# A change to a kernel

A Trainium2 kernel in Tile for eight cores. Each change is traced through the code before it is run; then its result is given, and at the end why.

## The inputs

From the reference program:

~~~python
D_MODEL = 1024
BATCH = 1
SEQ = 1024
DEPTH = 1
CHUNK = 64
N_META = 16
SWA_HEADS = 8
SWA_KV_HEADS = 2
SWA_HEAD_DIM = 64
SWA_WINDOW = 128
SWA_WIN_CHUNKS = SWA_WINDOW // CHUNK
MLA_HEADS = 4
MLA_NOPE = 128
MLA_ROPE = 64
MLA_V = 128
MLA_Q_LORA = 256
MLA_KV_LORA = 128
MLA_Q_BLOCK = 128
ROPE_BASE = 10000.0
REL_BUCKETS = 32
REL_MAX_DIST = 128
D_FF = 2816
EPS = 1e-6
NEG_INF = -1e30
SWA_Q_W = SWA_HEADS * SWA_HEAD_DIM
SWA_KV_W = SWA_KV_HEADS * SWA_HEAD_DIM
D_IN = SWA_Q_W + 2 * SWA_KV_W + MLA_Q_LORA + MLA_KV_LORA + MLA_ROPE
D_MIX_OUT = SWA_Q_W + MLA_HEADS * MLA_V
kernel_name = "hymba_swa_sink_mla_macaron"
_drawn_inputs = setup_float32
def setup_float32(seed: int = 0) -> dict:
    key = jax.random.key(0)
    ks = jax.random.split(key, 22)
    def nrm(k, shape, scale):
        return jax.random.normal(k, shape, jnp.float32) * scale
    def gain(k, shape):
        return 1.0 + 0.1 * jax.random.normal(k, shape, jnp.float32)
    return {
        "x": nrm(ks[0], (BATCH, SEQ, D_MODEL), 1.0),
        "meta_tokens": nrm(ks[1], (N_META, D_MODEL), 1.0),
        "g_ffn1": gain(ks[2], (DEPTH, D_MODEL)),
        "w1_gate": nrm(ks[3], (DEPTH, D_MODEL, D_FF), D_MODEL ** -0.5),
        "w1_up": nrm(ks[4], (DEPTH, D_MODEL, D_FF), D_MODEL ** -0.5),
        "w1_down": nrm(ks[5], (DEPTH, D_FF, D_MODEL), D_FF ** -0.5),
        "g_mix": gain(ks[6], (DEPTH, D_MODEL)),
        "w_in": nrm(ks[7], (DEPTH, D_MODEL, D_IN), D_MODEL ** -0.5),
        "sinks": nrm(ks[8], (DEPTH, SWA_HEADS), 1.0),
        "rel_bias": nrm(ks[9], (REL_BUCKETS, SWA_HEADS), 0.5),
        "g_q_lora": gain(ks[10], (DEPTH, MLA_Q_LORA)),
        "w_uq": nrm(ks[11], (DEPTH, MLA_Q_LORA, MLA_HEADS, MLA_NOPE + MLA_ROPE), MLA_Q_LORA ** -0.5),
        "g_kv_lora": gain(ks[12], (DEPTH, MLA_KV_LORA)),
        "w_uk": nrm(ks[13], (DEPTH, MLA_KV_LORA, MLA_HEADS, MLA_NOPE), MLA_KV_LORA ** -0.5),
        "w_uv": nrm(ks[14], (DEPTH, MLA_KV_LORA, MLA_HEADS, MLA_V), MLA_KV_LORA ** -0.5),
        "w_o": nrm(ks[15], (DEPTH, D_MIX_OUT, D_MODEL), D_MIX_OUT ** -0.5),
        "g_ffn2": gain(ks[16], (DEPTH, D_MODEL)),
        "w2_gate": nrm(ks[17], (DEPTH, D_MODEL, D_FF), D_MODEL ** -0.5),
        "w2_up": nrm(ks[18], (DEPTH, D_MODEL, D_FF), D_MODEL ** -0.5),
        "w2_down": nrm(ks[19], (DEPTH, D_FF, D_MODEL), D_FF ** -0.5),
        "g_final": gain(ks[20], (D_MODEL,)),
    }
def setup_float32(seed=0):
    import zlib
    import numpy as np
    out = dict(_drawn_inputs(seed))
    spreads = {}
    factors = {'sinks': 41.743, 'g_q_lora': 6.547, 'g_kv_lora': 4.594, 'rel_bias': 4.46, 'g_ffn2': 4.307}
    for name, (base, spread) in spreads.items():
        noise = np.random.default_rng([zlib.crc32(name.encode()), seed]).standard_normal(out[name].shape)
        drawn = base * np.exp(spread * noise) if base else spread * noise
        out[name] = __import__('jax').numpy.asarray(drawn.astype(out[name].dtype))
    for name, factor in factors.items():
        out[name] = (out[name] * factor).astype(out[name].dtype)
    return out
def setup_inputs():
    return {k: jnp.asarray(v).astype(jnp.bfloat16) for k, v in setup_float32(0).items()}
~~~

## The kernel

This version passes the check below. Parts that the changes do not touch are left out, as marked.

~~~python
import math
import ml_dtypes
import numpy as np
import concourse.bass as bass
import concourse.tile as tile
from concourse import mybir
from concourse.libnrt import PhysicalAddress, get_dma_mask_from_physical, logical_to_physical_core_id
BF = mybir.dt.bfloat16
F32 = mybir.dt.float32
F16 = mybir.dt.float16
ALU = mybir.AluOpType
ACTF = mybir.ActivationFunctionType
# ... lines 13 to 17 left out
NK = 1040
NB = 208
UW = 464
BIG = 60000.0
def input_shard_spec():
    return {
        "x": (None, PAIR, None),
        "meta_tokens": (PAIR, None),
        "w1_gate": (None, None, "hbm"),
        "w1_up": (None, None, "hbm"),
        "w1_down": (None, "hbm", None),
        "w2_gate": (None, None, "hbm"),
        "w2_up": (None, None, "hbm"),
# ... lines 31 to 36 left out
def _tables():
    inv = (np.float32(10000.0) ** (-np.arange(0, 64, 2, dtype=np.float32) / np.float32(64))).astype(np.float32)
    cs = np.zeros((8, 128, 130), np.float32)
    onehot = np.zeros((8, 32, UW), np.float32)
    bmask = np.zeros((8, 128, NB), np.float32)
    kmask = np.zeros((8, 2, NK), np.float32)
    for c in range(8):
# ... lines 44 to 46 left out
        cs[c] = np.concatenate([cos, cos, -sin, sin], axis=0)
# ... lines 48 to 61 left out
    return cs, onehot, bmask, kmask
def kernel(tc: tile.TileContext, ins: dict, outs: list) -> None:
    nc = tc.nc
    out = outs[0]
    cs_np, oh_np, bm_np, km_np = _tables()
    d_cs = nc.inline_tensor(cs_np, name="t_cs")
    d_oh = nc.inline_tensor(oh_np.astype(NPBF), name="t_oh")
    d_bm = nc.inline_tensor(bm_np.astype(NPBF), name="t_bm")
    d_km = nc.inline_tensor(km_np.astype(np.float16), name="t_km")
    d_id = nc.inline_tensor(np.eye(128).astype(NPBF), name="t_id")
    d_rev = nc.inline_tensor(np.eye(128)[::-1].copy().astype(NPBF), name="t_rev")
    ind = np.zeros((2, 512), np.float32)
    ind[0] = (np.arange(512) % 128 < 64)
# ... lines 75 to 80 stand in the diff
    with (
        tc.sbuf_pool(name="sb", bufs=1) as sb,
        tc.sbuf_pool(name="wk", bufs=2) as wk,
    ):
        def T(name, shape, dt=BF, tag=None):
            return sb.tile(shape, dt, name=name, tag=tag or name)
        ld = nc.sync.dma_start
        x2, mt = ins["x"][0], ins["meta_tokens"]
        xA, xB = T("xA", [128, 1024]), T("xB", [128, 1024])
        ident = T("ident", [128, 128])
        xm = T("xm", [4, 1024])
        g1b = T("g1b", [128, 8])
        tc.keep_in_program_order(nc.scalar.preload_act_table_set("natural_log_exp_and_others"))
# ... lines 94 to 106 stand in the diff
            for i in chunks:
                j0, w = GCH[i]
                for src, nm in ((wgate, "g"), (wup, "u")):
                    t = sb.tile([128, 8, w * 128], BF, name=f"w{n}{nm}{i}", tag=f"w{nm}{i}")
                    pat = "(p k) f -> p k f" if n == 1 else "(k p) f -> p k f"
                    ds.append(ld(t[:], src[0].rearrange(pat, k=8)[:, :, j0 * 128 : (j0 + w) * 128]))
                    ts[nm, i] = t
            return ts, ds
        def load_d(n, wdown):
            d, ds = [], []
            for i, (j0, w) in enumerate(DCH):
                t = sb.tile([128, w, 1024], BF, name=f"w{n}d{i}", tag=f"wd{i}")
                ds.append(ld(t[:], wdown[0, j0 * 128 : (j0 + w) * 128, :].rearrange("(j p) d -> p j d", p=128)))
                d.append(t)
            return d, ds
        def gpick(ts, nm, j):
            for i, (j0, w) in enumerate(GCH):
                if j0 <= j < j0 + w:
                    return ts[nm, i][:, :, (j - j0) * 128 : (j - j0 + 1) * 128]
        def dpick(ts, j):
            for t, (j0, w) in zip(ts, DCH):
                if j0 <= j < j0 + w:
                    return t[:, j - j0, :]
        relb, oh, bm = T("relb", [32, 8]), T("oh", [32, UW]), T("bm", [128, NB])
        gpid = nc.gpsimd.partition_id()
        def per_core(eng, t, d, p):
            eng.dma_start(t, d[:, :, :][bass.ds(p, 1)].rearrange("o p f -> (o p) f"))
# ... lines 134 to 141 stand in the diff
        xmo = T("xmo", [2, 1024])
        ld(xmo[:], mt[bass.ds(half * 2, 2), :])
        w1d, _ = load_d(1, ins["w1_down"])
        cs = T("cs", [128, 130], F32)
        per_core(nc.sync, cs[:], d_cs, pid)
        krx = T("krx", [66, NK], F16)
        per_core(nc.sync, krx[64:66], d_km, pid)
        qx = T("qx", [66, 512], F16)
        ld(qx[64:66], d_ind[:, :])
        fold = T("fold", [128, 128], F16)
        ld(fold[:], d_fold[:, :])
        rev = T("rev", [128, 128])
        ld(rev[:], d_rev[:, :])
        gb = T("gb", [128, 19])
        with nc.allow_non_contiguous_dma("small gains"):
            ld(gb[:, 0:8], ins["g_mix"][0].rearrange("(m p) -> p m", p=128))
            ld(gb[:, 8:16], ins["g_ffn2"][0].rearrange("(m p) -> p m", p=128))
            ld(gb[:, 16:18], ins["g_q_lora"][0].rearrange("(m p) -> p m", p=128))
            ld(gb[:, 18:19], ins["g_kv_lora"][0].rearrange("(m p) -> p m", p=128))
        win = T("win", [128, 8, 1216])
# ... lines 162 to 184 stand in the diff
        n2r = n2[:, 1]
        r2 = T("r2", [128, 1024])
        GROUP = [list(range(8))]
        def pair_send(cc, dst, src, sem):
            for arm in tc.SwitchCoreId([mybir.EngineType.Pool], n=128):
                me = arm.pa.phys
                pa = PhysicalAddress.from_phys(me ^ 1)
                cc.remote_dma(
                    dst, src, remote_sem=sem, pid=pa.pnc, routing_id=pa.rid,
                    dma_engine_mask=get_dma_mask_from_physical(me, me ^ 1),
# ... lines 195 to 204 stand in the diff
                return pool.tile(shape, dt, name=name, tag=tag, **kw)
            def rstd(r, ss, n):
                nc.scalar.activation(r, ss, ACTF.Ln, bias=epst[0 : ss.shape[0]], scale=1.0 / n)
# ... lines 208 to 271 stand in the diff
                    nc.tensor.matmul(pd[:], dpick(w1d, j)[:, m * 128 : (m + 1) * 128], hT[:, j, 130:260], start=j == 0, stop=j == 10)
                if m % 2:
                    nc.scalar.activation(s1[:, m, :], pd[:], ACTF.Copy, scale=0.5)
# ... lines 275 to 280 stand in the diff
            xmT = T("xmT", [128, 8, 2], F32)
            nc.vector.tensor_copy(xmT[:], pt[:])
# ... lines 283 to 370 stand in the diff
            psA_cm.__exit__(None, None, None)
        psS_cm = tc.psum_pool(name="psS", bufs=4, reuse_waits="tile")
        psS = psS_cm.__enter__()
        def t_tile(name, shape, dt=F32):
            return bank(psS, name, shape, dt, tag="t")
        def sc_tile(name, shape=[128, 2, 512]):
            return bank(psS, name, shape, F32, tag="sc", bufs=2)
        qa = T("qa", [128, 8, 128])
        nc.gpsimd.memset(qa[:], 0.0)
        rs8 = T("rs8", [128, 128], F32)
        nc.gpsimd.tensor_scalar(rs8[:], rs1[:, 0:128], 0.125, None, ALU.mult)
        vx, cm = T("vx", [128, 128]), T("cm", [128, 128], F16)
# ... lines 383 to 386 left out
        cqg, cqs = T("cqg", [128, 2, 128], F16), T("cqs", [128, 2, 128])
        qn, qt, ql = T("qn", [128, 4, 128], F16), T("qt", [128, 4, 128], F16), T("ql", [128, 4, 128], F16)
        rq, csq2 = T("rq", [128, 128], F32), T("csq2", [128, 128], F32)
        ckvR = ckvT[:].rearrange("p (r f) -> p r f", r=8)
        krR = krx[:].rearrange("p (r f) -> p r f", r=8)
        scale = 192.0 ** -0.5
        mixq, mix = T("mixq", [128, 1024]), T("mix", [128, 8, 128], tag="xmo")
        mx8, nm8, sm8, es8, ri8 = (T(n, [128, 8], F32) for n in ("mx8", "nm8", "sm8", "es8", "ri8"))
        psw = [T("psw%d" % a, [128, 4, 256], tag=("s1", "xown")[a]) for a in range(2)]
        for a in range(2):
            nc.gpsimd.memset(psw[a][:, :, NB:256], 0.0)
        ckv = T("ckv", [128, 9, 128], F16)
        pTs = [T("pTs%d" % a, [128, 4, 2, 128], tag=("sq1", "wkr")[a]) for a in range(2)]
        nmx, nms, sm, ri, mm = (T(n, [128, 4], F32) for n in ("nmx", "nms", "sm", "ri", "mm"))
        msb = T("msb", [128, 4, 16], F32)
        pm, pTm, ols = {}, {}, {}
        def proj2(name, c0, parts):
            p = t_tile(name, [128, 128])
            for i, n in enumerate(parts):
                for k in range(8):
                    nc.tensor.matmul(p[:], win[:, k, c0 : c0 + 128], n[:, k, 0:128], start=i + k == 0, stop=k == 7 and i == len(parts) - 1)
# ... lines 408 to 414 stand in the diff
        def swa_q(t):
            p = proj2("pqa", t * 128, (n1T,))
            nc.vector.tensor_tensor(qa[0:64, t, :], p[0:64], rs8[0:64], ALU.mult)
            nc.vector.tensor_tensor(qa[64:128, t + 4, :], p[64:128], rs8[64:128], ALU.mult)
        def q_norm():
            pqs = t_tile("pqs", [128, 128])
            for t in range(2):
                nc.tensor.matmul(pqs[:], ones[:], cqs[:, t, :], start=t == 0, stop=t == 1)
            rstd(rq[:], pqs[:], 256)
            nc.gpsimd.tensor_tensor(csq2[:], cs[:, 0:128], rq[:], ALU.mult)
        def q_nope():
            pn = t_tile("pn", [128, 4, 128])
            for h in range(4):
                for t in range(2):
                    nc.tensor.matmul(pn[:, h, :], wuq[:, t, h, 0:128], cqg[:, t, :], start=t == 0, stop=t == 1)
            nc.scalar.copy(qn[:], pn[:])
        def q_rope():
# ... lines 432 to 435 left out
            nc.vector.tensor_tensor(qt[:], pr[:], csq2[:].unsqueeze(1).to_broadcast([128, 4, 128]), ALU.mult)
        def q_latent():
            pl = t_tile("pl", [128, 4, 128])
            for h in range(4):
                nc.tensor.matmul(pl[:, h, :], wukT[:, h, :], qn[:, h, :], start=True, stop=True)
            nc.vector.tensor_tensor(ql[:], pl[:], rq[:].unsqueeze(1).to_broadcast([128, 4, 128]), ALU.mult)
        def q_fold():
            pqf = t_tile("pqf", [128, 512])
            nc.tensor.matmul(pqf[:], fold[:], qt[:].rearrange("p h q -> p (h q)"), start=True, stop=True)
            nc.scalar.copy(qx[0:64], pqf[0:64])
        def gathered():
            prev = (vpid + 7) % 8
            pv = kvall[:, bass.ds(prev, 1), :]
            nc.vector.tensor_copy(kband[:, 128:192], pv[:, 0, 0:64])
            nc.vector.tensor_copy(kband[:, 192:208].rearrange("p (r f) -> p r f", f=2), kvall[:, :, 64:66])
            nc.vector.tensor_copy(vx[:, 0:64], pv[:, 0, 66:130])
            nc.vector.tensor_copy(vx[:, 64:80].rearrange("p (r f) -> p r f", f=2), kvall[:, :, 130:132])
            nc.vector.tensor_copy(cm[:, 0:16].rearrange("p (r f) -> p r f", f=2), ckvR[:, :, 128:130])
        swt = {}
        def swa_scores(a):
            sc = sc_tile("sw").rearrange("p a (b c) -> p (a b) c", b=2)
            swt[a] = sc
            for i in range(4):
                nc.tensor.matmul(sc[:, i, 0:NB], rev[:], bias[:, 4 * a + i, :], start=True, stop=False)
                nc.tensor.matmul(sc[:, i, 0:NB], qa[:, 4 * a + i, :], kband[:], start=False, stop=True)
        def swa_exp(a):
            sc, c = swt[a], slice(4 * a, 4 * a + 4)
            nc.vector.tensor_reduce(mx8[:, c], sc[:, :, 0:NB], AX.X, ALU.max)
            nc.vector.tensor_tensor(mx8[:, c], mx8[:, c], snk[:, c], ALU.max)
            nc.vector.tensor_scalar(nm8[:, c], mx8[:, c], -1.0, None, ALU.mult)
            nc.gpsimd.tensor_tensor(es8[:, c], snk[:, c], nm8[:, c], ALU.add)
            for i in range(4):
                h = 4 * a + i
                nc.scalar.activation(psw[a][:, i, 0:NB], sc[:, i, 0:NB], ACTF.Exp, bias=nm8[:, h : h + 1])
            nc.scalar.activation(es8[:, c], es8[:, c], ACTF.Exp)
        def swa_turn(a):
            pt = t_tile("pts", [128, 4, 2, 128], BF)
            for i in range(4):
                for b in range(2):
                    nc.tensor.transpose(pt[:, i, b, :], psw[a][:, i, b * 128 : (b + 1) * 128], ident[:])
            nc.scalar.copy(pTs[a][:], pt[:])
        def swa_values(a):
# ... lines 478 to 482 left out
            nc.vector.tensor_tensor(sm8[:, c], pos[:, :, 64], es8[:, c], ALU.add)
            nc.vector.reciprocal(ri8[:, c], sm8[:, c])
            nc.vector.tensor_tensor(mixq[:, a * 256 : (a + 1) * 256].rearrange("p (h d) -> p h d", h=4), pos[:, :, 0:64],
                                    ri8[:, c].unsqueeze(2).to_broadcast([128, 4, 64]), ALU.mult)
        def swa_mix():
            pt = t_tile("ptmx", [128, 4, 128], BF)
            for k in range(4):
                nc.tensor.transpose(pt[:, k, :], mixq[:, k * 128 : (k + 1) * 128], ident[:])
            nc.vector.tensor_copy(mix[:, 0:4, :], pt[:])
        def turn_v():
            pt = t_tile("ptv", [128, 2, 128], BF)
            nc.tensor.transpose(pt[:, 0, :], vband[:, 0:128], ident[:])
            nc.tensor.transpose(pt[:, 1, :], vx[:], ident[:])
            nc.scalar.copy(vT[:, :, :, 0:64], pt[:].rearrange("p b (a d) -> p b a d", a=2))
        def turn_ckv():
            pt = t_tile("ptc", [128, 8, 128], F16)
            for i in range(8):
                nc.tensor.transpose(pt[:, i, :], ckvR[:, i, 0:128], identh[:])
            nc.vector.tensor_copy(ckv[:, 0:8, :], pt[:])
            pt = t_tile("ptc9", [128, 128], F16)
            nc.tensor.transpose(pt[:], cm[:], identh[:])
            nc.vector.tensor_copy(ckv[:, 8, :], pt[:])
        def mla_meta():
            pt = t_tile("ptms", [128, 4, 16])
            for h in range(4):
                o = pt[:, h, :].rearrange("p (r f) -> p r f", f=2)
                nc.tensor.matmul(o, ql[:, h, :], ckvR[:, :, 128:130], start=True, stop=False)
                nc.tensor.matmul(o, qx[:, h * 128 : (h + 1) * 128], krR[:, :, 128:130], start=False, stop=True)
            nc.vector.tensor_copy(msb[:], pt[:])
            nc.vector.tensor_reduce(mm[:], msb[:], AX.X, ALU.max)
        def mla_scores(h):
            sc = sc_tile("sc")
            hs = slice(h, h + 1)
# ... lines 516 to 519 left out
            nc.vector.tensor_reduce(nmx[:, hs], sc[:], AX.XY, ALU.max)
            nc.vector.tensor_scalar(nms[:, hs], nmx[:, hs], mm[:, hs], -scale, ALU.max, ALU.mult)
            p = T("p%d" % (h % 2), [128, 1152], F16)
            pm[h] = p
            nc.gpsimd.memset(p[:, NK:1152], 0.0)
            nc.scalar.activation(p[:, 1024:NK], msb[:, h, :], ACTF.Exp, bias=nms[:, hs], scale=scale)
            nc.scalar.activation(p[:, 0:1024].rearrange("p (a b) -> p a b", a=2), sc[:], ACTF.Exp, bias=nms[:, hs], scale=scale, accum_out=sm[:, hs])
        def mla_turn(h):
            p, hs = pm[h], slice(h, h + 1)
            pT = wk.tile([128, 9, 128], F16, name="pT", tag="pT")
            pTm[h] = pT
            pt = t_tile("ptp", [128, 8, 128], F16)
            for i in range(8):
                nc.tensor.transpose(pt[:, i, :], p[:, i * 128 : (i + 1) * 128], identh[:])
            p9 = t_tile("p9", [128, 128], F16)
            nc.tensor.transpose(p9[:], p[:, 1024:1152], identh[:])
            nc.vector.tensor_copy(pT[:, 0:8, :], pt[:])
            nc.vector.tensor_copy(pT[:, 8, :], p9[:])
            s2m = wk.tile([128, 1], F32, name="s2m", tag="s2m")
            nc.vector.tensor_reduce(s2m[:], p[:, 1024:NK], AX.X, ALU.add)
            nc.vector.tensor_tensor(sm[:, hs], sm[:, hs], s2m[:], ALU.add)
            nc.vector.reciprocal(ri[:, hs], sm[:, hs])
        def mla_values(h):
# ... lines 543 to 545 left out
            ols[h] = wk.tile([128, 128], BF, name="ol", tag="ol")
            nc.scalar.copy(ols[h][:], po[:])
        def mla_up(h):
            pu = t_tile("puv", [128, 128])
            nc.tensor.matmul(pu[:], ols[h][:], wuv[:, h, :], start=True, stop=True)
            nc.scalar.activation(mixq[:, 512 + h * 128 : 640 + h * 128], pu[:], ACTF.Copy, scale=ri[:, h : h + 1])
        def mla_mix(h):
            pt = t_tile("ptm2", [128, 128], BF)
            nc.tensor.transpose(pt[:], mixq[:, 512 + h * 128 : 640 + h * 128], ident[:])
            nc.vector.tensor_copy(mix[:, 4 + h, :], pt[:])
        pwo = []
        def wo_add(k, c):
            nc.tensor.matmul(pwo[c][:], mix[:, k, :], wo[:, k, c * 512 : (c + 1) * 512], start=k == 0, stop=k == 7)
        def residual(c):
# ... lines 560 to 566 stand in the diff
            swa_q(0)
            swa_q(1)
            q_norm()
            q_nope()
            swa_q(2)
            swa_q(3)
            q_rope()
            q_latent()
# ... lines 575 to 579 left out
        with tc.collective(replica_groups=GROUP, shared_outs=[n2r, r2[:], yall[:]], sems=9) as cc:
            s_n2, s_r2, *s_y = cc.sems
            with tc.manual_schedule(engines=ORDERED):
# ... lines 583 to 600 left out
                pwo.append(sc_tile("pwo0", [128, 512]))
# ... lines 602 to 612 left out
                pwo.append(sc_tile("pwo1", [128, 512]))
# ... lines 614 to 628 left out
            h2b = T("h2b", [128, 1024], tag="xB")
            nc.vector.tensor_copy(h2b[:, 0:512], pwo[0][:])
            nc.scalar.copy(h2b[:, 512:1024], pwo[1][:])
            ss2, r3 = T("ss2", [128, 2], F32), T("r3", [128, 1], F32)
            for c in range(2):
                j2 = wk.tile([128, 512], BF, name="j2", tag="jA")
                nc.scalar.activation(j2[:], h2b[:, c * 512 : (c + 1) * 512], ACTF.Square, accum_out=ss2[:, c : c + 1])
            n2u = T("n2u", [128, 8, 128], tag="n1T")
            for c in range(2):
                pt = t_tile("ptn", [128, 4, 128], BF)
                for m in range(4):
                    nc.tensor.transpose(pt[:, m, :], h2b[:, (4 * c + m) * 128 : (4 * c + m + 1) * 128], ident[:])
                nc.vector.tensor_tensor(n2u[:, 4 * c : 4 * c + 4, :], pt[:], gf2[:, 4 * c : 4 * c + 4].unsqueeze(2).to_broadcast([128, 4, 128]), ALU.mult)
            nc.vector.tensor_tensor(r3[:], ss2[:, 0:1], ss2[:, 1:2], ALU.add)
            rstd(r3[:], r3[:], 1024)
            tc.keep_in_program_order(nc.scalar.preload_act_table(ACTF.Silu))
            dg3 = T("dg3", [128, 128], F16)
            nc.vector.tensor_scalar(dg3[:], ident[:], r3[:], None, ALU.mult)
            pr3 = t_tile("pr3", [128, 128])
            nc.tensor.matmul(pr3[:], ones[:], dg3[:], start=True, stop=True)
            rs3 = T("rs3", [128, 128], F32)
            nc.vector.tensor_copy(rs3[:], pr3[:])
            for c in range(2):
                nc.vector.tensor_tensor(n2[:, 0, 4 * c : 4 * c + 4, :], n2u[:, 4 * c : 4 * c + 4, :],
                                        rs3[:].unsqueeze(1).to_broadcast([128, 4, 128]), ALU.mult)
            psS_cm.__exit__(None, None, None)
            psB_cm = tc.psum_pool(name="psB", bufs=8, reuse_waits="tile")
            psB = psB_cm.__enter__()
            pair_send(cc, n2r, n2[:, 0], s_n2)
            w2d, _ = load_d(2, ins["w2_down"])
            gfin = T("gfin", [128, 1024])
            gf_ap = ins["g_final"][:]
            ld(gfin[:], bass.AP(gf_ap.tensor, gf_ap.offset, [[0, 128], [1, 1024]]))
            h2h = T("h2h", [128, 11, 256], tag="hT")
            def gu2(j, who):
                n = 256 if who is None else 128
                pg, pu = bank(psB, "pg2", [128, n]), bank(psB, "pu2b", [128, n])
                g, u = gpick(w2, "g", j), gpick(w2, "u", j)
                for w, p in ((g, pg), (u, pu)):
# ... lines 668 to 670 left out
                sg = wk.tile([128, 256], F32, name="sg2", tag="sg")
                if who == 0:
                    gs = wk.tile([128, 2, 128], F32, name="gs", tag="gs")
# ... lines 674 to 679 left out
                c0 = 0 if who is None else who * 128
# ... lines 681 to 699 left out
            hg = T("hg", [128, 1024], F32)
# ... lines 701 to 716 left out
            for arm in tc.SwitchCoreId([mybir.EngineType.Pool], n=256):
                node, rank = arm.node_id_4, arm.logical % 8
                phys = [logical_to_physical_core_id(arm.logical - rank + r, node, trn_type="TRN2") for r in range(8)]
                if rank == 0:
                    for r in range(1, 8):
                        inc = bin(get_dma_mask_from_physical(phys[r], phys[0])).count("1")
                        cc.wait_inc(s_y[r - 1], inc, acquire=[yall[:, r, :]])
                else:
                    pa = PhysicalAddress.from_phys(phys[0], node_id=node)
                    cc.remote_dma(
                        yall[:, rank, :], y[:], remote_sem=s_y[rank - 1], pid=pa.pnc, routing_id=pa.rid,
# ... lines 728 to 734 left out
~~~

## The check

Each version is built for the chip and then run in the instruction-level simulator with its race detector on. The run must end, and the outputs must be finite and agree with the reference within bounds. A version can fail by a data race, a semaphore race, a deadlock, NaN or inf, wrong values, a read of memory that it has not written, or a refusal by the build. The simulator fills memory that was never written with NaN and refuses most reads of bytes that still belong to an earlier tile. Tile gives a tile its slot at its first write; tiles of one tag take their slots in the order in which the code first writes them, while other ready work may be reordered; a deadlock over slots is found when the kernel is built. The race detector takes semaphore waits and drains, with what follows from them, as order. Queue order serves between TensorE's matmuls and transposes, except in the row-tile case below; on another engine it does not order a compute instruction's write after an earlier compute instruction's read, whatever the distance. It also counts as data races, when nothing orders them, two engines on one PSUM bank and 32-partition quadrant, reads included; two matmuls from different row tiles of one tiling mode into one bank and quadrant; and two Pool instructions in which different Q7 cores both read or both write the same 16 partitions, the cores being counted from each operand's start partition. A wait on an engine's compute instruction covers its earlier compute instructions. Most reads of SBUF or PSUM bytes last written under another tensor's name are refused, padding included.

## Change 1, to the kernel above

~~~diff
--- before.py
+++ after.py
@@ -75,6 +75,7 @@
     ind[1] = 1 - ind[0]
     d_fold = nc.inline_tensor(np.tile(np.eye(64), (2, 2)).astype(np.float16), name="t_fold")
     d_ind = nc.inline_tensor((BIG * ind).astype(np.float16), name="t_ind")
+    ORDERED = {mybir.EngineType.PE, mybir.EngineType.DVE, mybir.EngineType.Activation}
     sync_dep = mybir.DependencyInfo(mybir.DependencyClass.Sync, mybir.DependencyReason.DATA)
     def after(dma, gate):
         tc.add_manual_dep(dma.ins, gate.ins.name, sync_dep, reason="load order")
@@ -94,13 +95,13 @@
         ld(xA[:], x2[0:128, :])
         ld(ident[:], d_id[:, :])
         ld(xB[:], x2[128:256, :])
-        ld(xm[:], mt[:, :])
-        ld(g1b[:], ins["g_ffn1"][0].rearrange("(p k) -> p k", k=8))
+        nc.gpsimd.dma_start(g1b[:], ins["g_ffn1"][0].rearrange("(p k) -> p k", k=8))
+        nc.gpsimd.dma_start(xm[:], mt[:, :])
         vpid = nc.vector.partition_id()
         vhalf = vpid % 2
         pid = nc.sync.partition_id()
         half = pid % 2
-        GCH = [(0, 2), (2, 3), (5, 3), (8, 3)]
+        GCH = [(0, 1), (1, 1), (2, 3), (5, 3), (8, 3)]
         DCH = [(0, 3), (3, 4), (7, 4)]
         def load_gu(n, wgate, wup, chunks):
             ts, ds = {}, []
@@ -134,8 +135,8 @@
         nc.gpsimd.dma_start(relb[:], ins["rel_bias"][:, :])
         per_core(nc.gpsimd, oh[:], d_oh, gpid)
         per_core(nc.gpsimd, bm[:], d_bm, gpid)
-        w1, _ = load_gu(1, ins["w1_gate"], ins["w1_up"], range(2))
-        w1x, _ = load_gu(1, ins["w1_gate"], ins["w1_up"], [2, 3])
+        w1, _ = load_gu(1, ins["w1_gate"], ins["w1_up"], range(3))
+        w1x, _ = load_gu(1, ins["w1_gate"], ins["w1_up"], [3, 4])
         w1.update(w1x)
         xown = T("xown", [128, 1024])
         ld(xown[:], x2[bass.ds(half * 128, 128), :])
@@ -162,23 +163,18 @@
         win_src = ins["w_in"][0].rearrange("(k p) n -> p k n", p=128)
         ld(win[:, :, 512:1216], win_src[:, :, 512:1216])
         wuq = T("wuq", [128, 2, 4, 192])
-        ld(wuq[:], ins["w_uq"][0].rearrange("(k p) h e -> p k h e", p=128))
         wuk = T("wuk", [128, 4, 128])
-        ld(wuk[:], ins["w_uk"][0])
         snk = T("snk", [128, 8])
-        sk_ap = ins["sinks"][:, :]
-        ld(snk[:], bass.AP(sk_ap.tensor, sk_ap.offset, [[0, 128], [1, 8]]))
         epst = T("epst", [128, 1], F32)
         nc.vector.memset(epst[:], EPS)
         g1 = T("g1", [128, 8], F32)
-        nc.gpsimd.tensor_copy(g1[:], g1b[:])
         identh = T("identh", [128, 128], F16)
-        nc.vector.tensor_copy(identh[:], ident[:])
+        nc.gpsimd.tensor_copy(identh[:], ident[:])
         ident2, ones = T("ident2", [128, 128]), T("ones", [128, 128])
         nc.gpsimd.memset(ones[:], 1.0)
         gf = T("gf", [128, 19], F32)
         gmix, gf2, gq, gkv = gf[:, 0:8], gf[:, 8:16], gf[:, 16:18], gf[:, 18:19]
-        r1, s1 = T("r1", [128, 8, 130]), T("s1", [128, 8, 130])
+        r1 = T("r1", [128, 8, 130])
         ckvT = T("ckvT", [128, NK], F16)
         kvall = T("kvall", [128, 8, 132])
         n2 = T("n2", [128, 2, 8, 128])
@@ -195,10 +191,10 @@
                 )
             cc.wait_inc(sem, 16, acquire=[dst])
         with tc.collective(
-            replica_groups=GROUP, shared_outs=[r1[:], ckvT[:], krx[0:64], kvall[:]], sems=2,
+            replica_groups=GROUP, shared_outs=[r1[:], ckvT[:], krx[0:64], kvall[:]], sems=4,
         ) as cc:
-            s_r1, s_kv = cc.sems
-            psA_cm = tc.psum_pool(name="psA", bufs=8, reuse_waits="tile")
+            s_r1, s_kv, s_kr, s_ck = cc.sems
+            psA_cm = tc.psum_pool(name="psA", bufs=7, reuse_waits="tile")
             psA = psA_cm.__enter__()
             def bank(pool, name, shape, dt=F32, tag="b", bufs=None):
                 kw = {} if bufs is None else {"bufs": bufs}
@@ -208,64 +204,104 @@
                 nc.scalar.activation(r, r, ACTF.Exp, scale=-0.5)
             warm = T("warm", [128, 512], tag="sq1")
             nc.vector.memset(warm[:], 0.0)
-            pwm = bank(psA, "pwm", [128, 512])
-            for _ in range(17):
+            pwm = bank(psA, "pwm", [128, 512], tag="x", bufs=1)
+            for _ in range(6):
                 nc.tensor.matmul(pwm[:], warm[:, 0:128], warm[:], start=True, stop=True)
+            xT = T("xT", [128, 8, 260], tag="hg")
+            xnT = T("xnT", [128, 8, 260], F16)
+            rsx = T("rsx", [128, 260], F32, tag="qn")
             jA, jV = wk.tile([128, 512], BF, name="jA", tag="jA"), wk.tile([128, 512], BF, name="jV", tag="jV")
             ssx, rx = T("ssx", [128, 2, 3], F32), T("rx", [128, 3], F32)
-            nc.vector.memset(ssx[:], 1.0)
-            for i, (src, n) in enumerate(((xA, 128), (xB, 128), (xm, 4))):
+            dgA, dgB, dgm = T("dgA", [128, 128], F16), T("dgB", [128, 128], F16), T("dgm", [4, 4], F16)
+            onesh = T("onesh", [128, 128], F16)
+            nc.gpsimd.memset(onesh[:], 1.0)
+            split = lambda t: t.rearrange("p k (h c) -> p k h c", h=2)
+            row = lambda t: t.rearrange("p (h c) -> p h c", h=2)
+            def squares(i, src, n):
                 nc.scalar.activation(jA[0:n], src[:, 0:512], ACTF.Square, accum_out=ssx[0:n, 0, i : i + 1])
                 nc.vector.scalar_tensor_tensor(jV[0:n], src[:, 512:1024], 1.0, src[:, 512:1024], ALU.mult, ALU.mult, accum_out=ssx[0:n, 1, i : i + 1])
-            nc.vector.tensor_tensor(rx[:], ssx[:, 0, :], ssx[:, 1, :], ALU.add)
-            rstd(rx[:], rx[:], 1024)
-            dgA, dgB, dgm = T("dgA", [128, 128], F16), T("dgB", [128, 128], F16), T("dgm", [4, 4], F16)
-            nc.vector.tensor_scalar(dgA[:], ident[:], rx[:, 0:1], None, ALU.mult)
-            nc.vector.tensor_scalar(dgB[:], ident[:], rx[:, 1:2], None, ALU.mult)
-            nc.vector.tensor_scalar(dgm[:], ident[0:4, 0:4], rx[0:4, 2:3], None, ALU.mult)
+            with tc.manual_schedule(engines=ORDERED):
+                nc.vector.memset(ssx[:], 1.0)
+                squares(0, xA, 128)
+                nc.vector.tensor_copy(g1[:], g1b[:])
+                ptx = [bank(psA, "ptx", [128, 2, 2, 128], BF) for _ in range(4)]
+                for h, src in ((0, xA), (1, xB)):
+                    for k in range(8):
+                        nc.tensor.transpose(ptx[k // 2][:, k % 2, h, :], src[:, k::8], ident[:])
+                ptm = bank(psA, "ptm", [128, 8, 2, 2], BF)
+                for k in range(8):
+                    nc.tensor.transpose(ptm[:, k].rearrange("p a b -> p (a b)"), xm[:, k::8], ident[0:4, 0:4])
+                gk = g1[:].unsqueeze(2).unsqueeze(3)
+                for i in range(4):
+                    dst = split(xT[:, 2 * i : 2 * i + 2, :])[:, :, :, 0:128]
+                    if i % 2:
+                        for k in range(2):
+                            nc.scalar.activation(dst[:, k], ptx[i][:, k], ACTF.Copy, scale=g1[:, 2 * i + k : 2 * i + k + 1])
+                    else:
+                        nc.vector.tensor_tensor(dst, ptx[i][:], gk[:, 2 * i : 2 * i + 2].to_broadcast([128, 2, 2, 128]), ALU.mult)
+                        if i == 0:
+                            nc.vector.tensor_tensor(split(xT[:])[:, :, :, 128:130], ptm[:], gk.to_broadcast([128, 8, 2, 2]), ALU.mult)
+                squares(1, xB, 128)
+                squares(2, xm, 4)
+                nc.vector.tensor_tensor(rx[:], ssx[:, 0, :], ssx[:, 1, :], ALU.add)
+                rstd(rx[:], rx[:], 1024)
+                tc.keep_in_program_order(nc.scalar.preload_act_table(ACTF.Silu))
+                nc.vector.tensor_scalar(dgA[:], ident[:], rx[:, 0:1], None, ALU.mult)
+                nc.vector.tensor_scalar(dgB[:], ident[:], rx[:, 1:2], None, ALU.mult)
+                nc.vector.tensor_scalar(dgm[:], ident[0:4, 0:4], rx[0:4, 2:3], None, ALU.mult)
+            def normalise_x():
+                prs = bank(psA, "prs", [128, 260], tag="x", bufs=1)
+                nc.tensor.matmul(prs[:, 0:128], onesh[:], dgA[:], start=True, stop=True)
+                nc.tensor.matmul(row(prs)[:, :, 128:130], onesh[0:4, :], dgm[:], start=True, stop=True)
+                nc.tensor.matmul(prs[:, 130:258], onesh[:], dgB[:], start=True, stop=True)
+                nc.vector.tensor_copy(rsx[:], prs[:])
+                nc.gpsimd.tensor_tensor(split(xnT[:])[:, :, :, 128:130], split(xT[:])[:, :, :, 128:130],
+                                        row(rsx)[:, :, 128:130].unsqueeze(1).to_broadcast([128, 8, 2, 2]), ALU.mult)
+                for k in range(8):
+                    nc.vector.scalar_tensor_tensor(row(xnT[:, k, :])[:, :, 0:128], ptx[k // 2][:, k % 2], g1[:, k : k + 1],
+                                                   row(rsx)[:, :, 0:128], ALU.mult, ALU.mult)
             bias = T("bias", [128, 8, NB])
-            pb = bank(psA, "pb", [8, UW])
-            nc.tensor.matmul(pb[:], relb[:], oh[:], start=True, stop=True)
-            ub = T("ub", [8, UW])
-            nc.scalar.copy(ub[:], pb[:])
-            ud = tc.dram_tile([8, UW], BF, name="ud")
-            nc.gpsimd.dma_start(ud[:, :], ub[:])
-            with nc.allow_non_contiguous_dma("toeplitz"):
-                for c0, n, o in ((0, 128, 64), (128, 64, 0), (192, 16, 320)):
-                    nc.gpsimd.dma_start(bias[:, :, c0 : c0 + n], bass.AP(ud.tensor, ud.offset + o, [[1, 128], [UW, 8], [1, n]]))
-            nc.gpsimd.tensor_tensor(bias[:], bias[:], bm[:].unsqueeze(1).to_broadcast([128, 8, NB]), ALU.add)
-            xnT = T("xnT", [128, 8, 260], F16)
-            pt = bank(psA, "ptm", [128, 8, 2, 2])
-            for k in range(8):
-                nc.tensor.matmul(pt[:, k].rearrange("p a b -> p (a b)"), xm[:, k::8], dgm[:], start=True, stop=True)
-            nc.vector.tensor_tensor(
-                xnT[:].rearrange("p k (h c) -> p k h c", h=2)[:, :, :, 128:130], pt[:],
-                g1[:].unsqueeze(2).unsqueeze(3).to_broadcast([128, 8, 2, 2]), ALU.mult)
-            for k in range(8):
-                pt = bank(psA, "ptx", [128, 2, 128])
-                nc.tensor.matmul(pt[:, 0, :], xA[:, k::8], dgA[:], start=True, stop=True)
-                nc.tensor.matmul(pt[:, 1, :], xB[:, k::8], dgB[:], start=True, stop=True)
-                dst = xnT[:, k, :].rearrange("p (h c) -> p h c", h=2)[:, :, 0:128]
-                if k % 2:
-                    nc.scalar.activation(dst, pt[:], ACTF.Copy, scale=g1[:, k : k + 1])
+            def relative_bias():
+                pb = bank(psA, "pb", [8, UW], tag="x", bufs=1)
+                nc.tensor.matmul(pb[:], relb[:], oh[:], start=True, stop=True)
+                ub = T("ub", [8, UW], tag="qt")
+                nc.vector.tensor_copy(ub[:], pb[:])
+                ud = tc.dram_tile([8, UW], BF, name="ud")
+                nc.gpsimd.dma_start(ud[:, :], ub[:])
+                with nc.allow_non_contiguous_dma("toeplitz"):
+                    for c0, n, o in ((0, 128, 64), (128, 64, 0), (192, 16, 320)):
+                        nc.gpsimd.dma_start(bias[:, :, c0 : c0 + n], bass.AP(ud.tensor, ud.offset + o, [[1, 128], [UW, 8], [1, n]]))
+            hT = T("hT", [128, 11, 260])
+            def gate_up(w, j, x, name):
+                p = bank(psA, name, [128, 260])
+                for k in range(8):
+                    nc.tensor.matmul(p[:], gpick(w1, w, j)[:, k, :], x[:, k, :], start=k == 0, stop=k == 7)
+                return p
+            def hidden(j, pg, pu, raw):
+                sg = wk.tile([128, 260], F32, name="sg", tag="sg")
+                if raw:
+                    gs = T("gs1_%d" % j, [128, 2, 260], F32, tag="s1")
+                    nc.vector.tensor_tensor(gs[:, 0], pg[:], rsx[:], ALU.mult)
+                    nc.vector.tensor_tensor(gs[:, 1], pu[:], rsx[:], ALU.mult)
+                    pg, pu = gs[:, 0], gs[:, 1]
                 else:
-                    nc.vector.tensor_scalar(dst, pt[:], g1[:, k : k + 1], None, ALU.mult)
-            tc.keep_in_program_order(nc.scalar.preload_act_table(ACTF.Silu))
-            hT = T("hT", [128, 11, 260])
-            for j in range(11):
-                pg, pu = bank(psA, "pg", [128, 260]), bank(psA, "pu", [128, 260])
-                g, u = gpick(w1, "g", j), gpick(w1, "u", j)
-                for k in range(8):
-                    nc.tensor.matmul(pg[:], g[:, k, :], xnT[:, k, :], start=k == 0, stop=k == 7)
-                for k in range(8):
-                    nc.tensor.matmul(pu[:], u[:, k, :], xnT[:, k, :], start=k == 0, stop=k == 7)
-                sg = wk.tile([128, 260], F32, name="sg", tag="sg")
-                nc.scalar.activation(sg[:], pg[:], ACTF.Silu)
+                    pg, pu = pg[:], pu[:]
+                nc.scalar.activation(sg[:], pg, ACTF.Silu)
                 nc.vector.tensor_tensor(hT[:, j, bass.ds(vhalf * 130, 130)], sg[:, 0:130], pu[:, 0:130], ALU.mult)
                 nc.vector.tensor_tensor(hT[:, j, bass.ds(130 - vhalf * 130, 130)], sg[:, 130:260], pu[:, 130:260], ALU.mult)
+            with tc.manual_schedule(engines=ORDERED):
+                first = [[gate_up(w, 0, xT, "p" + w) for w in "gu"]]
+                normalise_x()
+                first.append([gate_up(w, 1, xT, "p" + w) for w in "gu"])
+                for j in range(2):
+                    hidden(j, *first[j], True)
+                relative_bias()
+                for j in range(2, 11):
+                    hidden(j, gate_up("g", j, xnT, "pg"), gate_up("u", j, xnT, "pu"), False)
             tc.keep_in_program_order(nc.scalar.preload_act_table_set("natural_log_exp_and_others"))
             nc.gpsimd.tensor_copy(gf[:], gb[:])
             nc.gpsimd.tensor_scalar(ident2[:], ident[:], 2.0, None, ALU.mult)
+            s1 = T("s1", [128, 8, 130])
             for m in range(8):
                 pd = bank(psA, "pdp", [128, 130])
                 for j in range(11):
@@ -275,6 +311,7 @@
                 else:
                     nc.vector.tensor_scalar(s1[:, m, :], pd[:], 0.5, None, ALU.mult)
             pair_send(cc, r1[:], s1[:], s_r1)
+            nc.gpsimd.tensor_tensor(bias[:], bias[:], bm[:].unsqueeze(1).to_broadcast([128, 8, NB]), ALU.add)
             pt = bank(psA, "ptmo", [128, 8, 2], BF)
             for k in range(8):
                 nc.tensor.transpose(pt[:, k, :], xmo[:, k * 128 : (k + 1) * 128], ident[0:2, 0:2])
@@ -283,88 +320,94 @@
             nc.vector.tensor_tensor(r1[:, :, 128:130], r1[:, :, 128:130], xmT[:], ALU.add)
             n1T, n1L = T("n1T", [128, 8, 130]), T("n1L", [128, 8, 130], tag="xm")
             h1b, sq1 = T("h1b", [128, 8, 130]), T("sq1", [128, 8, 130])
-            for m in range(8):
-                pd = bank(psA, "pdo", [128, 130])
-                for j in range(11):
-                    nc.tensor.matmul(pd[:], dpick(w1d, j)[:, m * 128 : (m + 1) * 128], hT[:, j, 0:130], start=j == 0, stop=False)
-                nc.tensor.matmul(pd[:, 0:128], xown[:, m * 128 : (m + 1) * 128], ident2[:], start=False, stop=True)
-                h = wk.tile([128, 130], F32, name="h1", tag="h1", bufs=3)
-                gate = nc.vector.scalar_tensor_tensor(h[:], pd[:], 0.5, r1[:, m, :], ALU.mult, ALU.add)
-                gate1 = gate if m == 0 else gate1
-                nc.scalar.activation(n1T[:, m, :], h[:], ACTF.Copy, scale=gmix[:, m : m + 1])
-                nc.scalar.activation(sq1[:, m, :], h[:], ACTF.Square)
-                nc.vector.scalar_tensor_tensor(n1L[:, m, :], h[:], gmix[:, m : m + 1], n1T[:, m, :], ALU.mult, ALU.subtract)
-                nc.gpsimd.tensor_copy(h1b[:, m, :], h[:])
-            qld = []
-            for h in range(8):
-                c0 = (h % 4) * 128 + (h // 4) * 64
-                qld.append(ld(win[:, :, c0 : c0 + 64], win_src[:, :, h * 64 : (h + 1) * 64]))
-            for d in qld:
-                after(d, gate1)
             wkr, wqr = T("wkr", [128, 8, 128]), T("wqr", [128, 2, 4, 128])
             nc.gpsimd.tensor_copy(wkr[:, :, 0:64], win[:, :, 1152:1216])
             nc.gpsimd.tensor_copy(wkr[:, :, 64:96], win[:, :, 1184:1216])
             nc.gpsimd.tensor_copy(wkr[:, :, 96:128], win[:, :, 1152:1184])
+            def proj(name, lhs, parts=(n1T,)):
+                p = bank(psA, name, [128, 130])
+                for i, n in enumerate(parts):
+                    for k in range(8):
+                        nc.tensor.matmul(p[:], lhs(k), n[:, k, :], start=i + k == 0, stop=k == 7 and i == len(parts) - 1)
+                return p
+            rs1, css, rkv = T("rs1", [128, 130], F32), T("css", [128, 130], F32), T("rkv", [128, 130], F32)
+            kt, cr, csq = T("kt", [128, 130], F16), T("cr", [128, 130], F32), T("csq", [128, 130])
+            krs, ckvs, kvs = T("krs", [64, 130], F16), T("ckvs", [128, 130], F16), T("kvs", [128, 2, 66])
+            kband, vband = T("kband", [128, NB]), T("vband", [128, NB])
+            wukT = T("wukT", [128, 4, 128])
+            with tc.manual_schedule(engines=ORDERED):
+                hs = []
+                def low(m):
+                    nc.vector.scalar_tensor_tensor(n1L[:, m, :], hs[m][:], gmix[:, m : m + 1], n1T[:, m, :], ALU.mult, ALU.subtract)
+                for m in range(8):
+                    pd = bank(psA, "pdo", [128, 130])
+                    for j in range(11):
+                        nc.tensor.matmul(pd[:], dpick(w1d, j)[:, m * 128 : (m + 1) * 128], hT[:, j, 0:130], start=j == 0, stop=False)
+                    nc.tensor.matmul(pd[:, 0:128], xown[:, m * 128 : (m + 1) * 128], ident2[:], start=False, stop=True)
+                    h = wk.tile([128, 130], F32, name="h1", tag="h1", bufs=4)
+                    hs.append(h)
+                    gate = nc.vector.scalar_tensor_tensor(h[:], pd[:], 0.5, r1[:, m, :], ALU.mult, ALU.add)
+                    gate1 = gate if m == 0 else gate1
+                    nc.scalar.activation(n1T[:, m, :], h[:], ACTF.Copy, scale=gmix[:, m : m + 1])
+                    nc.scalar.activation(sq1[:, m, :], h[:], ACTF.Square)
+                    if m:
+                        low(m - 1)
+                    nc.gpsimd.tensor_copy(h1b[:, m, :], h[:])
+                low(7)
+                pss = bank(psA, "pss", [128, 130])
+                for m in range(8):
+                    nc.tensor.matmul(pss[:], ones[:], sq1[:, m, :], start=m == 0, stop=m == 7)
+                rstd(rs1[:], pss[:], 1024)
+                nc.gpsimd.tensor_tensor(css[:], cs[:], rs1[:], ALU.mult)
+                pc = proj("pc", lambda k: win[:, k, 1024:1152], (n1T, n1L))
+                nc.vector.tensor_tensor(cr[:], pc[:], rs1[:], ALU.mult)
+                nc.scalar.activation(csq[:], cr[:], ACTF.Square)
+                pkv = [proj("pkv", lambda k: win[:, k, c0 : c0 + 128]) for c0 in (512, 640)]
+                pcs = bank(psA, "pcs", [128, 130])
+                nc.tensor.matmul(pcs[:], ones[:], csq[:], start=True, stop=True)
+                for i in range(2):
+                    nc.vector.tensor_tensor(kvs[:, i, :], pkv[i][:, 64:130], rs1[:, 64:130], ALU.mult)
+                rstd(rkv[:], pcs[:], 128)
+                pk = proj("pk", lambda k: wkr[:, k, :])
+                nc.vector.tensor_tensor(kband[:, 0:128], pkv[0][:, 0:128], rs1[:, 0:128], ALU.mult)
+                gate2 = nc.vector.scalar_tensor_tensor(ckvs[:], cr[:], gkv, rkv[:], ALU.mult, ALU.mult)
+                nc.vector.tensor_tensor(kt[:], pk[:], css[:], ALU.mult)
+                pkf = bank(psA, "pkf", [128, 130])
+                nc.tensor.matmul(pkf[:], fold[:], kt[:], start=True, stop=True)
+                nc.scalar.copy(krs[:], pkf[0:64])
+                nc.vector.tensor_tensor(vband[:, 0:128], pkv[1][:, 0:128], rs1[:, 0:128], ALU.mult)
+                pw = bank(psA, "pw", [128, 512], BF)
+                for h in range(4):
+                    nc.tensor.transpose(pw[:, h * 128 : (h + 1) * 128], wuk[:, h, :], ident[:])
+                nc.scalar.copy(wukT[:], pw[:].rearrange("p (h n) -> p h n", h=4))
+            qld = [ld(wuk[:], ins["w_uk"][0]), ld(wuq[:], ins["w_uq"][0].rearrange("(k p) h e -> p k h e", p=128))]
+            for h in range(8):
+                c0 = (h % 4) * 128 + (h // 4) * 64
+                qld.append(ld(win[:, :, c0 : c0 + 64], win_src[:, :, h * 64 : (h + 1) * 64]))
+            sk_ap = ins["sinks"][:, :]
+            qld.append(ld(snk[:], bass.AP(sk_ap.tensor, sk_ap.offset, [[0, 128], [1, 8]])))
+            for d in qld:
+                after(d, gate1)
             nc.gpsimd.tensor_copy(wqr[:, :, :, 0:64], wuq[:, :, :, 128:192])
             nc.gpsimd.tensor_copy(wqr[:, :, :, 64:96], wuq[:, :, :, 160:192])
             nc.gpsimd.tensor_copy(wqr[:, :, :, 96:128], wuq[:, :, :, 128:160])
-            pw = bank(psA, "pw", [128, 1024], BF)
-            for h in range(4):
-                nc.tensor.transpose(pw[:, h * 128 : (h + 1) * 128], wuk[:, h, :], ident[:])
-            wukT = T("wukT", [128, 4, 128])
-            nc.scalar.copy(wukT[:], pw[:, 0:512].rearrange("p (h n) -> p h n", h=4))
-            def proj(name, lhs, w=130, parts=(n1T,)):
-                p = bank(psA, name, [128, w])
-                for i, n in enumerate(parts):
-                    for k in range(8):
-                        nc.tensor.matmul(p[:], lhs(k), n[:, k, 0:w], start=i + k == 0, stop=k == 7 and i == len(parts) - 1)
-                return p
-            pk = proj("pk", lambda k: wkr[:, k, :])
-            pss = bank(psA, "pss", [128, 130])
-            for m in range(8):
-                nc.tensor.matmul(pss[:], ones[:], sq1[:, m, :], start=m == 0, stop=m == 7)
-            rs1 = T("rs1", [128, 130], F32)
-            rstd(rs1[:], pss[:], 1024)
-            pc = proj("pc", lambda k: win[:, k, 1024:1152], 130, (n1T, n1L))
-            css = T("css", [128, 130], F32)
-            nc.gpsimd.tensor_tensor(css[:], cs[:], rs1[:], ALU.mult)
-            kt = T("kt", [128, 130], F16)
-            cr = T("cr", [128, 130], F32)
-            nc.vector.tensor_tensor(cr[:], pc[:], rs1[:], ALU.mult)
-            nc.vector.tensor_tensor(kt[:], pk[:], css[:], ALU.mult)
-            csq = T("csq", [128, 130])
-            nc.scalar.activation(csq[:], cr[:], ACTF.Square)
-            kvs = T("kvs", [128, 2, 66])
-            kband, vband = T("kband", [128, NB]), T("vband", [128, NB])
-            for i, (c0, dst) in enumerate(((512, kband), (640, vband))):
-                p = proj("pkv", lambda k: win[:, k, c0 : c0 + 128])
-                nc.vector.tensor_tensor(kvs[:, i, :], p[:, 64:130], rs1[:, 64:130], ALU.mult)
-                nc.vector.tensor_tensor(dst[:, 0:128], p[:, 0:128], rs1[:, 0:128], ALU.mult)
-            pkf = bank(psA, "pkf", [128, 130])
-            nc.tensor.matmul(pkf[:], fold[:], kt[:], start=True, stop=True)
-            krs = T("krs", [64, 130], F16)
-            nc.scalar.copy(krs[:], pkf[0:64])
-            pcs = bank(psA, "pcs", [128, 130])
-            nc.tensor.matmul(pcs[:], ones[:], csq[:], start=True, stop=True)
-            rkv = T("rkv", [128, 130], F32)
-            rstd(rkv[:], pcs[:], 128)
-            ckvs = T("ckvs", [128, 130], F16)
-            gate2 = nc.vector.scalar_tensor_tensor(ckvs[:], cr[:], gkv, rkv[:], ALU.mult, ALU.mult)
-            cc.remote_dma_broadcast_einops(
-                krx[0:64].rearrange("p (r f) -> p r f", r=8), krs[:], remote_sem=s_kv, repeat="R p f -> S p R f")
-            cc.remote_dma_broadcast_einops(
-                kvall[:], kvs[:].rearrange("p a b -> p (a b)"), remote_sem=s_kv, repeat="R p f -> S p R f")
-            cc.remote_dma_broadcast_einops(
-                ckvT[:].rearrange("p (r f) -> p r f", r=8), ckvs[:], remote_sem=s_kv, repeat="R p f -> S p R f")
-            cc.wait_inc(s_kv, 48, acquire=[ckvT[:], krx[0:64], kvall[:]])
+            for dst, src, sem in (
+                (kvall[:], kvs[:].rearrange("p a b -> p (a b)"), s_kv),
+                (ckvT[:].rearrange("p (r f) -> p r f", r=8), ckvs[:], s_ck),
+                (krx[0:64].rearrange("p (r f) -> p r f", r=8), krs[:], s_kr),
+            ):
+                cc.remote_dma_broadcast_einops(dst, src, remote_sem=sem, repeat="R p f -> S p R f")
+            cc.wait_inc(s_kv, 16, acquire=[kvall[:]])
+            cc.wait_inc(s_ck, 16, acquire=[ckvT[:]])
+            cc.wait_inc(s_kr, 16, acquire=[krx[0:64]])
             wuv = T("wuv", [128, 4, 128])
-            w2, w2ds = load_gu(2, ins["w2_gate"], ins["w2_up"], [0])
+            w2, w2ds = load_gu(2, ins["w2_gate"], ins["w2_up"], [0, 1])
             w2ds.append(ld(wuv[:], ins["w_uv"][0]))
             wo = T("wo", [128, 8, 1024])
             wo_src = ins["w_o"][0].rearrange("(t p) n -> p t n", p=128)
             w2ds.append(ld(wo[:, 0:4, :], wo_src[:, 0:4, :]))
             w2ds.append(ld(wo[:, 4:8, :], wo_src[:, 4:8, :]))
-            w2x, ds = load_gu(2, ins["w2_gate"], ins["w2_up"], [1, 2, 3])
+            w2x, ds = load_gu(2, ins["w2_gate"], ins["w2_up"], [2, 3, 4])
             w2.update(w2x)
             for d in w2ds + ds:
                 after(d, gate2)
@@ -408,7 +451,7 @@
             return p
         def latent_q(t):
             p = proj2("pq", 768 + t * 128, (n1T, n1L))
-            cqr = wk.tile([128, 128], F32, name="cqr", tag="h1", bufs=3)
+            cqr = wk.tile([128, 128], F32, name="cqr", tag="h1", bufs=4)
             nc.vector.tensor_tensor(cqr[:], p[:], rs1[:, 0:128], ALU.mult)
             nc.scalar.activation(cqg[:, t, :], cqr[:], ACTF.Copy, scale=gq[:, t : t + 1])
             nc.scalar.activation(cqs[:, t, :], cqr[:], ACTF.Square)
@@ -560,7 +603,6 @@
             for m in range(4):
                 nc.tensor.matmul(pwo[c][:, m * 128 : (m + 1) * 128], h1b[:, 4 * c + m, 0:128], ident[:], start=False, stop=False)
         yall = T("yall", [128, 8, 1024], tag="win")
-        ORDERED = {mybir.EngineType.PE, mybir.EngineType.DVE, mybir.EngineType.Activation}
         with tc.manual_schedule(engines=ORDERED):
             latent_q(0)
             latent_q(1)
~~~

### Trace

1. Hunks in order.
- `ORDERED` moves up to the top of the kernel. The last hunk deletes the old definition.
- `g1b` and `xm` now load from the Pool queue. `GCH` has five chunks (tags `wg0..4`, `wu0..4`), and w1 is loaded as `range(3)` then `[3, 4]`.
- The loads of `wuq`, `wuk` and `snk` leave the early section. `g1` is copied on VectorE and `identh` on Pool. `s1` is allocated later.
- The first collective has 4 semaphores. `psA` goes to 7 `b` banks plus one `x` bank.
- The front end is rewritten: transposes into `ptx`/`ptm`, `xT` (tag `hg`), `rsx` (tag `qn`), `ub` (tag `qt`), `gs1_0/1` (tag `s1`), and hidden tiles 0 and 1 on raw x.
- The `bias` mask add moves after the pair send.
- The middle section goes into a `manual_schedule` block, with `h1` at 4 buffers and `wukT` filled at its end. The loads of `wuk`, `wuq`, `win` and `snk` follow it.
- The three broadcasts get a semaphore each. The w2 chunks are regrouped. `cqr` uses `bufs=4`.

2. `ORDERED` is used from the first collective on and is now defined before `after`. That closes.

3. `GCH` widths are 1+1+3+3+3 = 11. `gpick(w1, "g", 0)` finds chunk 0, j=1 chunk 1, j=2..4 chunk 2, and j=10 chunk 4 at offset 2. `w1` holds 0..2, and `w1.update(w1x)` adds 3 and 4. For w2, `[0, 1]` plus `[2, 3, 4]` also covers all five, with equal widths under equal tags.

4. PSUM slots. `pwm`, `prs` and `pb` share the single `x` bank, and 7+1 = 8 banks. `ptx` takes four `b` slots (512 bf16 = 1 KiB each, one bank), `ptm` the fifth, and `pg`/`pu` of j=0 the sixth and seventh.

Can j=1 get its two slots? `ptm` is freed after the VectorE write of the 128:130 columns of `xT`. `ptx[0]` is freed after the k=0 and k=1 trips in `normalise_x`. Those need `rsx`, which comes from `prs`, whose matmuls stand on TensorE before `gate_up(w, 1, ...)`. VectorE needs nothing of j=1 before then, so there is no cycle. `pb` needs the `x` slot after `prs`, freed by the copy into `rsx`.

5. Bank sharing by two engines. `ptx[1]` and `ptx[3]` are read by ScalarE into `xT` and later by VectorE in `normalise_x`. VectorE first needs `rsx`; the `prs` matmuls follow all sixteen j=0 matmuls, which read those `xT` writes. The Trainium skill's TensorE page says matmuls complete in program order, so the ScalarE reads are finished by then. Closed.

6. `prs` contents. Columns 0:128 come from `dgA`, 130:258 from `dgB`, and 128, 129, 258, 259 from `dgm`. All 260 are written before `tensor_copy(rsx[:], prs[:])`. Each matmul has `start=True` on disjoint columns and none accumulates later, so clearing the bank's bits costs nothing. K=128 and K=4 are not two row tiles of one mode. The output view is `[128, 2, 2]` against a `[4, 4]` moving operand; both have four columns. Whether the builder wants equal ranks is not printed, so a small doubt stays.

7. Operands. The `scalar_tensor_tensor` in `normalise_x` has one PSUM tensor (`ptx`) and one SBUF tensor (`rsx`). The raw products have `pg` or `pu` with `rsx`. The PSUM page's limit of one PSUM tensor input per VectorE instruction is kept. Pool's product reads `xT` and `rsx`, both SBUF. The transposes write bf16 in unit-step runs of 128 or 4 elements starting on 4-byte boundaries, so the paired-slot warning does not bite.

8. Shared tags. Under `s1` the first writes go `gs1_0`, `gs1_1`, `s1`, `psw0`, as in the code. `gs1_1` waits for the `Silu` of j=0, earlier on ScalarE, and for the two `hT` products of j=0, earlier on VectorE. `xT` is 4160 bytes against 4096 of `hg`; `rsx` is 1040 against 1024; `gs1_*` is 2080, equal to `s1`. Growth is small.

9. Middle block, `h1`. At m=0 `low` is skipped, at m=4 `low(3)` runs, and `low(7)` follows the loop. Trip 4 reuses slot 0, whose last VectorE reader `low(0)` ran in trip 1, and whose ScalarE and Pool readers need nothing later. No cycle.

10. Semaphores. Each of `s_kv`, `s_ck` and `s_kr` has one broadcast and one wait of 16. The old form had 48 for three broadcasts, so 16 each agrees. Each acquire names the matching destination.

11. Moved loads: who writes `wuk` before its read? `wuk = T("wuk", [128, 4, 128])` only declares it, and the line `ld(wuk[:], ins["w_uk"][0])` that stood under it is deleted. The end of the middle block has `nc.tensor.transpose(pw[:, h * 128 : (h + 1) * 128], wuk[:, h, :], ident[:])` for h = 0..3, then `nc.scalar.copy(wukT[:], ...)`. Only after the block comes `qld = [ld(wuk[:], ins["w_uk"][0]), ...`.

Could Tile hoist the load above the transposes? Dependencies are traced in program order. A read followed by a write of the same tile is a write-after-read, so the load must come after the four transposes. `after(d, gate1)` only adds a wait on the m=0 gate; it creates no edge from the load to TensorE. `manual_schedule` also keeps TensorE in written order.

Could another printed line have filled `wuk`? None does, and no other tile carries that tag. For h=0 the read covers `wuk[:, 0, :]`, for h=3 `wuk[:, 3, :]`; all 512 columns are unwritten. The slot is not even given by then, since a tile gets it at its first write.

12. The other moved loads. `wuq` is loaded before the three `wqr` copies that read it. The q columns of `win` are loaded before `swa_q`, and the block reads only 512:1216, loaded earlier. `snk` is read first in `swa_exp`. These three close; `wuk` alone has its reader ahead of its writer.

13. Ranking. Step 11 holds on every schedule: four transposes read a tile that nothing has written, and the late load cannot be moved ahead of them. The rank doubt of step 6 is only possible. How the unwritten tile shows itself is less certain: the read itself may be refused, or the missing slot may surface at build as a cycle or an error. A refused read of never-written memory is the likeliest form, ahead of any NaN passing through `wukT`.

Verdict before the run: it reads memory that it has not written, or goes out of bounds (chance of passing: 4 in 100).

### Result

The version produced NaN or inf.

~~~text
concourse.bass_interp.WorkerFailure: Worker process crashed during simulation: 3 (exit code 1), 4 (exit code 1)
Worker 3 raised bass_rust.NonfiniteError: pw_1043 has 65536 nan elements, 100%
(The other workers' errors are in this exception's `raised`, and on stderr.)
~~~

## Trying a fix

Step 11 found this fault. `pw_1043` is the `pw` bank, and its 65536 NaN elements are 128 × 512: all four transposes of `wuk` read unwritten memory. They must follow the load; moving them after it keeps the load gated by `gate1`.

~~~diff
--- before.py
+++ after.py
@@ -377,8 +377,4 @@
                 nc.scalar.copy(krs[:], pkf[0:64])
                 nc.vector.tensor_tensor(vband[:, 0:128], pkv[1][:, 0:128], rs1[:, 0:128], ALU.mult)
-                pw = bank(psA, "pw", [128, 512], BF)
-                for h in range(4):
-                    nc.tensor.transpose(pw[:, h * 128 : (h + 1) * 128], wuk[:, h, :], ident[:])
-                nc.scalar.copy(wukT[:], pw[:].rearrange("p (h n) -> p h n", h=4))
             qld = [ld(wuk[:], ins["w_uk"][0]), ld(wuq[:], ins["w_uq"][0].rearrange("(k p) h e -> p k h e", p=128))]
             for h in range(8):
@@ -389,4 +385,8 @@
             for d in qld:
                 after(d, gate1)
+            pw = bank(psA, "pw", [128, 512], BF)
+            for h in range(4):
+                nc.tensor.transpose(pw[:, h * 128 : (h + 1) * 128], wuk[:, h, :], ident[:])
+            nc.scalar.copy(wukT[:], pw[:].rearrange("p (h n) -> p h n", h=4))
             nc.gpsimd.tensor_copy(wqr[:, :, :, 0:64], wuq[:, :, :, 128:192])
             nc.gpsimd.tensor_copy(wqr[:, :, :, 64:96], wuq[:, :, :, 160:192])
~~~

The transposes now follow the load in program order, so Tile makes them wait for its data. The load waits for `gate1`, which needs nothing from them, so no cycle arises. `pw` stays the last tile of tag `b` in `psA`, and `wukT` is still written before `q_latent`. The instruction and byte counts stay the same. What remains is a race or a value fault later in the rewritten code that the NaN hid. Chance of passing: 85 in 100.

The patched version passed the check.

The run confirms that the transposes, placed after the load, clear the NaN and that no hidden fault followed; the patched version was not run on a chip. The patch cures the fault. It gives up the written place of the transposes and of the copy into `wukT` inside the `manual_schedule` block. Tracing the `wuk` load inside the block, between `gate1` and the transposes, would be another place; no run tested it.

## Why change 1 failed

Tile takes dependencies in program order, so a load traced after a read is a write after that read and cannot serve it. That rule decides the case and comes from how Tile works; the NaN fill is the check's. Before the change, the `wuk` load stood directly under its declaration, ahead of the transposes.

On a chip the harm is real, though not run there: the transposes would take whatever bytes lay in that memory, and `q_latent` multiplies by `wukT`, so the latent queries would be wrong.

The trace in hindsight. Step 11 decided it and holds: the `wuk` transposes stand ahead of the only load. The cause was right, the likeliest form of failure was not.

Step 13 is false where it says "A refused read of never-written memory is the likeliest form, ahead of any NaN passing through `wukT`": the read executed and NaN filled `pw`. Its thought of a cycle or an error at build did not come about either; the version was built and reached the simulator.

The rank doubt of step 6 is settled, since the patched version keeps that `prs` matmul and its view unchanged and passes. The passing run likewise met no fault in the slots of steps 4 and 9 or the three waits of 16 in step 10.

To carry over. When a change moves a load down, check every reader of that tile that the load passes, in a scheduled block or outside one: Tile orders a later-written load after the earlier reads, and a manual dependency on another instruction does not reverse that.
